# A change to a kernel

A Trainium2 kernel in raw Bass. Each change is traced through the code before it is run; then its result is given, and at the end why.

## The inputs

From the reference program:

~~~python
D_MODEL = 1024
BATCH = 1
SEQ = 1024
DEPTH = 1
DEC_BATCH = 8
DEC_SEQ = 1
PAST_LEN = 2048
PAGE_SIZE = 128
N_HEADS = 8
HEAD_DIM = 64
N_KV_HEADS = 2
GROUP = N_HEADS // N_KV_HEADS
ROT_DIM = HEAD_DIM // 4
ROPE_THETA = 500000.0
CMP_BLOCK = 32
CMP_STRIDE = 16
CMP_HIDDEN = 64
SEL_BLOCK = 64
N_SEL = 16
SEL_FORCE = 1.0e6
WINDOW = 512
Q_BLOCK = 128
D_RNN = D_MODEL
RNN_BLOCKS = 8
RNN_BW = D_RNN // RNN_BLOCKS
CONV_W = 4
RG_C = 8.0
N_EXPERTS = 64
TOP_K = 6
D_EXPERT = 256
D_SHARED = 256
ROUTED_SCALE = 2.5
MOE_BLOCK = 128
DN_ALPHA = (2.0 * DEPTH) ** 0.25
DN_BETA = (8.0 * DEPTH) ** -0.25
LN_EPS = 1e-5
Q_WIDTH = N_HEADS * HEAD_DIM
KV_WIDTH = 2 * N_KV_HEADS * HEAD_DIM
IN_SPLITS = (Q_WIDTH, KV_WIDTH, KV_WIDTH, KV_WIDTH, 3 * N_HEADS, D_RNN, D_RNN, D_MODEL, D_MODEL)
N_IN = sum(IN_SPLITS)
F32 = jnp.float32
kernel_name = 'hybrid_nsa_rglru_moe_deepnorm_step'
~~~

The reference program's inputs, by name, type and shape:

~~~text
x_prompt: float32 [1, 1024, 1024]
x_sample: float32 [8, 1, 1024]
cache_cmp_kv: float32 [1, 160, 128, 2, 2, 64]
cache_sel_kv: float32 [1, 160, 128, 2, 2, 64]
cache_win_kv: float32 [1, 8, 512, 2, 2, 64]
state_conv: float32 [1, 8, 3, 1024]
state_rnn: float32 [1, 8, 1024]
page_table: int32 [8, 16]
w_in: float32 [1, 1024, 5400]
conv_w: float32 [1, 4, 1024]
conv_b: float32 [1, 1024]
w_rg_a: float32 [1, 8, 128, 128]
b_rg_a: float32 [1, 1024]
w_rg_i: float32 [1, 8, 128, 128]
b_rg_i: float32 [1, 1024]
lru_lambda: float32 [1, 1024]
cmp_pos_k: float32 [1, 32, 64]
cmp_pos_v: float32 [1, 32, 64]
w_cmp_k1: float32 [1, 32, 64, 64]
w_cmp_k2: float32 [1, 64, 64]
w_cmp_v1: float32 [1, 32, 64, 64]
w_cmp_v2: float32 [1, 64, 64]
w_branch_attn: float32 [1, 512, 1024]
w_branch_rnn: float32 [1, 1024, 1024]
w_out: float32 [1, 1024, 1024]
ln1_g: float32 [1, 1024]
ln1_b: float32 [1, 1024]
w_router: float32 [1, 1024, 64]
router_bias: float32 [1, 64]
w_exp_gate: float32 [1, 64, 1024, 256]
w_exp_up: float32 [1, 64, 1024, 256]
w_exp_down: float32 [1, 64, 256, 1024]
w_sh_gate: float32 [1, 1024, 256]
w_sh_up: float32 [1, 1024, 256]
w_sh_down: float32 [1, 256, 1024]
ln2_g: float32 [1, 1024]
ln2_b: float32 [1, 1024]
~~~

## The kernel

This version passes the check below. Parts that the changes do not touch are left out, as marked.

~~~python
from contextlib import ExitStack
import numpy as np
import concourse.bass as bass
from concourse import mybir
F32 = mybir.dt.float32
I32 = mybir.dt.int32
U32 = mybir.dt.uint32
ALU = mybir.AluOpType
ACT = mybir.ActivationFunctionType
AX = mybir.AxisListType.X
P = 128
D = 1024
KT = D // P
# ... lines 14 to 101 left out
def attention_plan():
    units, per, qk, rel = [], {}, 0, 0
    G, lo = 0, 0
    for i in range(7, -1, -1):
        units.append(dict(i=i, kind="c", n=2, group=None, after=None))
        for j in range(4):
# ... lines 108 to 112 left out
            for p, (kind, c, t0, n) in enumerate(parts):
# ... lines 114 to 145 left out
def build(nc, a, o, x1_dram, y_dram):
    ctx = ExitStack()
    with ctx:
        arena = ctx.enter_context(nc.sbuf_tensor("arena", [P, 52736], F32))
# ... lines 150 to 276 left out
        s124 = [[at(20480, 4, P), at(20992, 4, P), at(21504, 4, P)], [at(22016, 4, P), at(41104, 4, P), at(41616, 4, P)]]
        OPERAND = {"wb": (RT, 4, [at(42400 + 2064 * m, 4, HT) for m in range(3)]),
                   "wa": (AT, 2, [at(48592 + 1032 * m, 2, HT) for m in range(3)]),
                   "in": (xT, 4, [at(12256, 4, HT), at(14320, 4, HT), at(50592, 4, HT)])}
        assert E0 + 8256 + 2 * NTOK == 41104
        def quarter(x, h, j):
            return x[:, h * HT + j * QT:h * HT + (j + 1) * QT]
        def quarters(x, j):
            return x.rearrange("p (t j c) -> p t j c", t=2, j=2)[:, :, j, :]
        x1T = at(4000, KT, NTOK)
        x1tok = at(12256, NT, D)
        xr = at(21472, 2, D)
        lnw = at(25568, 4, D)
        st = at(29664, 2, 16)
        wout = at(42400, KT, D)
        assert E0 == 30784 and E0 + 8256 + 3 * NTOK <= 42400
        wrt = at(29760, KT, NE)
        wsg = at(39040, KT, DE)
        wsu = at(50592, KT, DE)
        wsd = at(48192, 2, D)
        shT = at(21472, 2, NTOK)
        sil = at(41088, NTOK)
        HA = 23536
        sc = at(HA, NT, NE)
        Mm = at(HA + 576, NT, NE)
        idxf = at(HA + 1152, NT, 8)
        rb = at(HA + 1224, NE)
        selv = at(HA + 1288, NE)
        sel8 = at(HA + 1352, 8)
        wk = at(HA + 1360, 8)
        oh = at(HA + 1368, TOPK, NE)
        tmp6 = at(30272, TOPK, NE)
        tabf = at(30272, 2, P)
        cnt = at(45120, NT, NE)
        cum = at(45696, NT + 1, NE)
        pos = at(46336, NT, NE)
        lift = at(46912, NT, NE)
        nbl, cs, base, step8, ebase = (at(50240 + NE * k, NE) for k in range(5))
        ridx = at(42120, NE)
        dstf = at(42184, TOPK)
        blkf = at(42192, NT, 2, 8)
        tabb = at(42340, 4)
        at_row = at(45120, 2, TOPK, P)
        at_blk = at(46656, 2, TOPK, P)
        assert HA + 1368 + 384 <= 25568
        wex = arena[:, 30784:38976].rearrange("p (h s k n) -> p h s k n", h=2, s=2, k=KT)
        wexd = at(38976, 2, 2, D)
        up_w = [wex[:, :, 0], wex[:, :, 1], at(4000, 2, KT * DE).rearrange("p h (k n) -> p h k n", k=KT), at(12256, 2, KT * DE).rearrange("p h (k n) -> p h k n", k=KT)]
        down_w = [wexd[:, 0], wexd[:, 1], at(8096, 2, D), at(16352, 2, D)]
        s_set = [sem(f"wset{w}") for w in range(4)]
        xg = at(43072, 2, D)
        xgT = at(45120, 2, KT, P)
        hsl = at(47168, 2, DE)
        hh_ = at(47680, 2, DE)
        hT = at(48192, 2, 2, P)
        ysb = at(48704, 2, D)
        ACC0 = 16
        ACC = [ACC0, ACC0 + NTOK]
        y_rows = y_dram.rearrange("b p d -> (b p) d")[0:ACC0 + 2 * NTOK, :]
        acc_rows = [y_rows[r0:r0 + NTOK, :] for r0 in ACC]
        other = at(30784, NT, D)
        wtab = y_dram.rearrange("b p d -> (b p d) ()")[0:NTOK * 8, :]
        assert NTOK * 8 <= ACC0 * D
        pgidx = isb("pgidx", [P, BD])
        i8 = isb("i8", [P, 8], U32)
        dsti = isb("dsti", [P, 2, TOPK])
        rowb = isb("rowb", [P, 2, 8])
        slotall = isb("slotall", [P, P])
        tokall = isb("tokall", [P, P])
        idxs = isb("idxs", [P, 2])
        dsts = isb("dsts", [P, 2])
        izero = isb("izero", [P, 3])
        pause = isb("pause", [P, 2])
        blke = isb("blke", [1, P])
        nblk = isb("nblk", [1, 4])
        widx = rowb[:, 0, 0:2]
        wrow = at(29700, 2)
        met = [sem("pe_met"), sem("act_met"), sem("dve_met")]
        s_load = [sem(f"load{k}") for k in range(5)]
        s_const = s_load[4]
        Y_IN = {m: (s_load[k], (48, 48, 48, 64, 80)[k]) for k, m in enumerate((0, 1, 2, 4, 6))}
        s_x = [sem(f"x_in{k}") for k in range(4)]
        s_xin = s_x[2:4]
        s_wta = sem("wta_in")
        s_wtb = sem("wtb_in")
        cmpc_mm = sem("cmpc_mm")
        cmpc_ev = sem("cmpc_ev")
        x_turned = sem("x_turned")
        xT_ready = sem("xT_ready")
        tok_mm = sem("tok_mm")
        tok_ev = sem("tok_ev")
        rope_done = sem("rope_done")
        tok_turned = sem("tok_turned")
        tokT_ready = sem("tokT_ready")
        out_done = sem("out_done")
        s_w1 = sem("w1_in")
        cmp_mm = sem("cmp_mm")
        cmp_ev = sem("cmp_ev")
        qk_done = sem("qk_done")
        mx_done = sem("mx_done")
        exp_done = sem("exp_done")
        coef_done = sem("coef_done")
        scale_done = sem("scale_done")
        pt_done = sem("pt_done")
        pt_ev = [sem("pt_ev0"), sem("pt_ev1")]
        pv_done = sem("pv_done")
        o_ev = sem("o_ev")
        rel_done = sem("rel_done")
        fall_done = sem("fall_done")
        for name in ("gu_mm", "gu_free", "xg", "xgT_mm", "xgT_ev", "yd", "ix", "pg"):
            sem(name + "0"), sem(name + "1")
        for name in ("y_mm", "y_ev", "y_ev2", "hT_mm", "hT_ev", "sl_done"):
            sem(name)
        block = ctx.enter_context(nc.Block())
        PC = 8
        CT_BANKS = (5, 0, 6)
        WIN_AT = {2: (0, 1, 2), 3: (3, 4, 5), 4: (6, 7)}
        ct_at = {}
        for b in range(BD):
            for u in range(8):
                ct_at["c", b, u] = len(ct_at)
                if u in (3, 5, 7) and (u - 3) // 2 < len(WIN_AT.get(b - 1, ())):
                    ct_at["w", WIN_AT[b - 1][(u - 3) // 2]] = len(ct_at)
            if b == 6:
                ct_at["s"], ct_at["p"] = len(ct_at), len(ct_at) + 1
        NCT = len(ct_at)
        CMP_OUT, CMP_S, GROUP, PC_T, CMP_PV = 1, 3, 7, 9, 11
        SEL_U = 4 * BD
        HALF = [slice(0, 32), slice(32, 64)]
        col = [32 * (b % 2) + 8 * (b // 2) for b in range(BD)]
        SEL_BC = [(2 * (m // 8) + m % 2, m % 8 // 2) for m in range(4 * BD)]
        def window_seq(b, u):
            w = WIN_AT.get(b - 1, ())
            return w[(u - 3) // 2] if u in (3, 5, 7) and (u - 3) // 2 < len(w) else None
        GP = [slice(0, 64), slice(64, 128)]
        def rows_of(t):
            return P if t < NT - 1 else BD
        TAIL = [NT - 1] + list(range(NT - 1))
        ORDER = [NT - 1, NT - 2] + list(range(NT - 2))
        CT_AT = {j: 2 * (j - 2) for j in range(2, 6)}
        before = {n: 2 * NT + 3 * (2 + n // 2) + n + (1 if n % 2 == 0 else 3) for n in range(8)}
        ct_bank = [6 + before[n] % 2 for n in range(8)]
        GATE, UP = (2, 3, 1), (4, 5, 0)
        stream = []
        for n in range(KT):
            stream += [("in", C_U + n * P), ("in", C_G + n * P)]
        stream += [("in", C_A), ("in", C_B)]
        stream += [("wb", n * P) for n in range(KT)] + [("wa", n * P) for n in range(KT)]
        for n in range(1, KT):
            stream += [("in", C_A + n * P), ("in", C_B + n * P)]
        RING = 4
        due, filled = [], [0] * RING
        for b, (kind, _) in enumerate(stream):
            filled[b % RING] += 32 if kind == "wa" else 16
            due.append(filled[b % RING])
        s_ring = [sem(f"ring{k}") for k in range(RING)]
        SEL_IN = [(sem("sg0"), 16), (sem("sg1"), 16), (sem("pg0"), 80), (sem("pg1"), 80), (sem("pg0"), 96), (sem("pg1"), 96), (sem("sg0"), 32), (sem("sg1"), 32)]
        w_used = sem("w_used")
        PAIRS = [(2 * KT + 2 + 2 * i, stream[2 * KT + 2 + 2 * i][0]) for i in range(2 * KT - 1)]
        PROD, PEV, ADD = 7, 3, 5
        st_mm = sem("st_mm")
# ... lines 438 to 447 left out
        def _(sp):
            def x_tile(t):
                n = rows_of(t)
                src = a["x_prompt"][t * P:(t + 1) * P, :] if n == P else a["x_sample"]
                sp.dma_start(xin[0:n, t % 4, :], src).then_inc(s_x[t % 4], 16)
            sp.dma_start(ident, a["consts"][:, 0:P]).then_inc(s_load[0], 16)
            x_tile(0)
            for h in range(2):
                sp.dma_start(wta[:, 4 * h:4 * h + 4, 0:KV], a["w_in"][512 * h:512 * h + 512, QW:QW + KV].rearrange("(k p) n -> p k n", p=P)).then_inc(s_wta, 16)
            sp.dma_start(wta[:, :, KV:KV + 24], a["w_in"][:, QW + 3 * KV:TOKW].rearrange("(k p) n -> p k n", p=P)).then_inc(s_wta, 16)
            for t in range(1, 4):
                x_tile(t)
            for k in range(KT):
                sp.dma_start(wtb[:, k, 0:QW], a["w_in"][k * P:(k + 1) * P, 0:QW]).then_inc(s_wtb, 16)
                sp.dma_start(wtb[:, k, QW:QW + 2 * KV], a["w_in"][k * P:(k + 1) * P, QW + KV:QW + 3 * KV]).then_inc(s_wtb, 16)
            for t in range(4, NT):
                sp.wait_ge(x_turned, 2 * (t - 3))
                x_tile(t)
            sp.dma_start(arena[:, P:NCONST], a["consts"][:, P:NCONST]).then_inc(s_const, 16)
            for r in range(8):
                sp.dma_start(pgidx[r::8, :], a["page_table"].rearrange("b j -> j b"), allow_slow_non_contiguous=True).then_inc(sem("ptab_in"), 16)
            sp.wait_ge(x_turned, 2 * NT)
            for kv in range(2):
                w1 = a["w1k" if kv == 0 else "w1v"].rearrange("(m p q) d f -> q m d p f", m=2, p=8, q=2)
                for q in range(2):
                    for m in range(2):
                        sp.dma_start(W1[GP[q], kv, :, m * 64:m * 64 + 64], w1[q, m]).then_inc(s_w1, 16)
                sp.dma_start(W2[0:64, kv, :], a["w2k" if kv == 0 else "w2v"]).then_inc(s_w1, 16)
                for g in range(2):
                    sp.dma_start(crow[64:66, :, kv * P + g * 64:kv * P + g * 64 + 64],
                                 a["posk" if kv == 0 else "posv"].rearrange("(m s) d -> m s d", m=2)).then_inc(s_w1, 16)
            sp.wait_ge(cmpc_ev, 8)
            sp.dma_start(o["cmp_p"].rearrange("(t p) c -> p t c", p=P), kvraw[:, 1:9, 0:KV]).then_inc(out_done, 16)
            sp.wait_ge(out_done, 16)
            sp.dma_start(crow[0:64, :, :].rearrange("p s c -> p (s c)"), o["cmp_p"].rearrange("(n s) c -> n (s c)", s=16)).then_inc(s_w1, 16)
            sp.dma_start(o["win_s"][:, 0:WINDOW - 1, :], a["win"][:, 1:WINDOW, :]).then_inc(out_done, 16)
            sp.dma_start(o["conv_s"][:, 0:2, :], a["state_conv"][:, 1:3, :]).then_inc(out_done, 16)
            sp.wait_ge(rope_done, NT)
            sp.dma_start(o["sel_p"].rearrange("(t p) c -> p t c", p=P), kvraw[:, 1:9, KV:2 * KV]).then_inc(out_done, 16)
            sp.dma_start(o["win_p"].rearrange("(t p) c -> p t c", p=P), kvraw[:, 5:9, 2 * KV:3 * KV]).then_inc(out_done, 16)
            sp.dma_start(o["cmp_s"], kvraw[0:BD, 0, 0:KV]).then_inc(out_done, 16)
            sp.dma_start(o["sel_s"], kvraw[0:BD, 0, KV:2 * KV]).then_inc(out_done, 16)
            sp.dma_start(o["win_s"][:, WINDOW - 1, :], kvraw[0:BD, 0, 2 * KV:3 * KV]).then_inc(out_done, 16)
            for m in met:
                sp.wait_ge(m, 1)
            sp.wait_ge(out_done, 8 * 16)
            for b in range(BD):
                sp.dma_start(wKV[:, b, :, :], a["win"][b].rearrange("(t p) c -> p t c", p=P)).then_inc(sem("win_in"), 16)
            sv = sem("win_in")
            sp.wait_ge(sem("dk2_used"), 16)
            for b in range(2):
                sp.dma_start(early[b], a["w_in"][:, stream[b][1]:stream[b][1] + P].rearrange("(k p) n -> p k n", p=P)).then_inc(s_ring[b], 16)
            sp.wait_ge(sem("dk2_used"), 24)
            sp.dma_start(wra, a["w_rg_a"].rearrange("n c d -> c n d")).then_inc(sv, 16)
            sp.dma_start(wri, a["w_rg_i"].rearrange("n c d -> c n d")).then_inc(sv, 16)
            sp.dma_start(vrows[0:24], a["state_conv"].rearrange("b r (k c) -> (b r) k c", c=P)).then_inc(sv, 16)
            sp.dma_start(vrows[24:32], a["state_rnn"].rearrange("b (k c) -> b k c", c=P)).then_inc(sv, 16)
            sp.dma_start(vrows[32:36], a["conv_w"].rearrange("r (k c) -> r k c", c=P)).then_inc(sv, 16)
            for k, nm in enumerate(("conv_b", "b_rg_a", "b_rg_i", "lru_lambda")):
                sp.dma_start(vrows[36 + k:37 + k], a[nm].rearrange("r (k c) -> r k c", c=P)).then_inc(sv, 16)
            sp.wait_ge(sem("dk2_used"), SEL_U + 1)
            for b, (kind, c0) in enumerate(stream):
                if b < 2:
                    continue
                if b >= RING:
                    held = (b - RING - PAIRS[0][0]) // 2
                    sp.wait_ge(*((st_mm, 2 * PROD * (held + 1)) if held >= 0 else (w_used, b - RING + 1)))
                s = b % RING
                if kind == "wa":
                    for g in range(2):
                        sp.dma_start(ring[GP[g], s, 0:4, :],
                                     a["w_branch_attn"].rearrange("(g j d) n -> g d j n", g=2, j=4)[g, :, :, c0:c0 + P]).then_inc(s_ring[s], 16)
                else:
                    w = a["w_in"] if kind == "in" else a["w_branch_rnn"]
                    sp.dma_start(ring[:, s, :, :], w[:, c0:c0 + P].rearrange("(k p) n -> p k n", p=P)).then_inc(s_ring[s], 16)
                if b == 2 * KT + RING - 1:
                    sp.wait_ge(sem("vec_ev"), 3)
                    wide = lambda x: x.rearrange("r (k c) -> r k c", c=P)
                    sp.dma_start(wide(o["conv_p"]), orows[0:3]).then_inc(out_done, 16)
# ... lines 527 to 536 stand in the diff
                t = TAIL[m]
                n = rows_of(t)
                src = a["x_prompt"][t * P:(t + 1) * P, :] if n == P else a["x_sample"]
                sp.dma_start(xr[0:n, m % 2, :], src).then_inc(s_xin[m % 2], 16)
            x_in(0)
            x_in(1)
            for k, nm in enumerate(("ln1_g", "ln1_b", "ln2_g", "ln2_b")):
                sp.dma_start(lnw[:, k, :], a[nm].broadcast_to([P, D])).then_inc(sem("wrt_in"), 16)
            sp.dma_start(wrt, a["w_router"].rearrange("(k p) n -> p k n", p=P)).then_inc(sem("wrt_in"), 16)
            sp.dma_start(rb, a["router_bias"].broadcast_to([P, NE])).then_inc(sem("wrt_in"), 16)
            sp.dma_start(wsg, a["w_sh_gate"].rearrange("(k p) n -> p k n", p=P)).then_inc(s_load[3], 16)
            sp.dma_start(wsu, a["w_sh_up"].rearrange("(k p) n -> p k n", p=P)).then_inc(s_load[3], 16)
            for m, t in enumerate(TAIL):
                n = rows_of(t)
                if m + 2 < NT:
                    sp.wait_ge(sem("xr_used"), m + 1)
                    x_in(m + 2)
                sp.wait_ge(sem("x1_done"), m + 1)
                sp.dma_start(x1_dram[t * P:t * P + n, :], x1tok[0:n, t, :]).then_inc(sem("x1_out"), 16)
            sp.wait_ge(sem("mix_mm"), NT)
            sp.dma_start(wsd, a["w_sh_down"].rearrange("(k p) n -> p k n", p=P)).then_inc(s_load[2], 16)
            def gate_up_in(w, x):
                for h, name in enumerate(("w_exp_gate", "w_exp_up")):
                    sp.dma_start(up_w[w][:, h].rearrange("p k n -> p (k n)"),
                                 a[name][bass.ds(x, 1), :, :].rearrange("u (p k) n -> (u p) (k n)", p=P)).then_inc(s_set[w], 16)
            def down_in(w, x):
                sp.dma_start(down_w[w].rearrange("p k n -> p (k n)"),
                             a["w_exp_down"][bass.ds(x, 1), :, :].rearrange("u (p k) n -> (u p) (k n)", p=P)).then_inc(s_set[w], 16)
            for w in range(2):
                gate_up_in(w, w)
            sp.wait_ge(sem("held"), 4)
            for t in range(NT):
                n = rows_of(t)
                sp.dma_start(acc_rows[1][t * P:t * P + n, :], xg[0:n, 0, :]).then_inc(sem("set_out"), 16)
            sp.wait_ge(sem("M_done"), NT)
            sp.dma_start(wtab[0:SEQ * 8, :].rearrange("(t p k) o -> p t (k o)", p=P, k=8), wfin[:, 0:NT - 1, :]).then_inc(sem("set_out"), 16)
            sp.dma_start(wtab[SEQ * 8:NTOK * 8, :].rearrange("(p k) o -> p (k o)", k=8), wfin[0:BD, NT - 1, :]).then_inc(sem("set_out"), 16)
            sp.wait_ge(sem("shT_done"), 2)
            down_in(0, 0)
            sp.wait_ge(sem("sh_mm"), 4)
            gate_up_in(2, 2)
            down_in(2, 2)
            sp.wait_ge(sem("table_step"), 4)
            down_in(1, 1)
            for t in range(NT):
                n = rows_of(t)
                sp.wait_ge(sem("acc_done"), t + 1)
                sp.dma_start(acc_rows[0][t * P:t * P + n, :], x1tok[0:n, t, :]).then_inc(sem("x1_out"), 16)
            blocks = sp.value_load(nblk[0:1, 0:1], min_val=NE, max_val=NBLK)
            landed = [sp.value_load(nblk[0:1, 1 + s:2 + s], min_val=8 * NE, max_val=8 * NBLK) for s in range(2)]
            sp.wait_ge(sem("x1_out"), 32 * NT)
            gate_up_in(3, 3)
            down_in(3, 3)
            def spare_in(q, w):
                x = sp.value_load(blke[0:1, bass.ds(q * 4 + w, 1)], min_val=0, max_val=NE - 1)
                sp.wait_ge(sem(f"gu_mm{w % 2}"), q * 2 + w // 2)
                gate_up_in(w, x)
                sp.wait_ge(sem("y_mm"), q * 4 + w - 1)
                down_in(w, x)
            with sp.Fori(1, NE // 4) as q:
                for p in range(2):
                    experts = [sp.value_load(blke[0:1, bass.ds(q * 4 + 2 * p + s, 1)], min_val=0, max_val=NE - 1) for s in range(2)]
                    for s, x in enumerate(experts):
                        sp.wait_ge(sem(f"gu_mm{s}"), q * 2 + p)
                        gate_up_in(2 * p + s, x)
                    for s, x in enumerate(experts):
                        sp.wait_ge(sem("y_mm"), q * 4 + 2 * p + s - 1)
                        down_in(2 * p + s, x)
            for lo, hi in SPARE:
                with sp.If(blocks > 2 * lo):
                    with sp.Fori(lo // 2, hi // 2) as q:
                        with sp.If(q * 4 < blocks):
                            spare_in(q, 0)
                            with sp.If(q * 4 + 1 < blocks):
                                spare_in(q, 1)
                                with sp.If(q * 4 + 2 < blocks):
                                    spare_in(q, 2)
                                    with sp.If(q * 4 + 3 < blocks):
# ... lines 615 to 618 left out
            for (m, (s, _)), hi in zip(Y_IN.items(), list(Y_IN)[1:] + [NT]):
# ... lines 620 to 631 left out
        def _(pe):
# ... lines 633 to 705 left out
            pe.wait_ge(s_load[0], 16)
# ... lines 707 to 975 left out
            def product(b, bank, rhs, kts):
                w = early[b] if b < 2 else ring[:, b % RING]
                pe.wait_ge(s_ring[b % RING], due[b])
# ... lines 979 to 1014 left out
                        ins = pv(b, PTb[:, t, col[b]:col[b] + 8], v, last=t == NPG - 1)
            E.do(ins, sem("dk2_used"))
            pe.wait_ge(sem("vec_ev"), 1)
            product(1, 3, xT, KT)
            pe.wait_ge(sem("win_read"), 2)
            for h4 in range(2):
                ins = turn(PS[:, 6, h4 * P:(h4 + 1) * P], ob[:, h4 * P:(h4 + 1) * P], P)
            E.do(ins, sem("dt_done"))
            for n in range(KT):
                if n:
                    pe.wait_ge(sem("r_ev"), n)
                    product(2 * n, 0, xT, KT)
                    pe.wait_ge(sem("i_ev"), n)
                    product(2 * n + 1, 3, xT, KT)
                    pe.wait_ge(sem("stg_done"), n)
                    if n > 1:
                        pe.wait_ge(sem("stg_ev"), n - 1)
                    E.do(turn(PS[0:20, 6, 0:P], stg[:, :], P), sem("stg_T"))
                pe.wait_ge(sem("xc_done"), n + 1)
                for c in range(3):
                    ins = mm(PS[:, c, 0:CH], wra[:, n, :], xc[:, c * CH:(c + 1) * CH], start=True, stop=True)
                E.do(ins, sem("r_mm"))
                pe.wait_ge(sem("g_ev"), n + 1)
                for c in range(3):
                    ins = mm(PS[:, 3 + c, 0:CH], wri[:, n, :], xc[:, c * CH:(c + 1) * CH], start=True, stop=True)
                E.do(ins, sem("i_mm"))
            def pair(i):
                b, kind = PAIRS[i]
                rhs, kh, (t2, t3, t4) = OPERAND[kind]
                w1, w2 = ring[:, b % RING], ring[:, (b + 1) % RING]
                s1, s2, s4 = s124[i % 2]
                def prod(bank, lhs, l0, right, r0, c0, first):
                    for k in range(kh):
                        ins = mm(PS[:, bank, 0:QT], lhs[:, l0 + k, :], right[:, r0 + k, c0:c0 + QT],
                                 start=first and k == 0, stop=k == kh - 1, skip_group_check=True)
                    return ins
                for j in range(2):
                    u, bank, c0 = 2 * i + j, 4 * j, j * QT
                    c1 = HT + c0
                    if j == 0:
                        pe.wait_ge(s_ring[b % RING], due[b])
                        pe.wait_ge(s_ring[(b + 1) % RING], due[b + 1])
                    if i:
                        pe.wait_ge(st_ev, PEV * (u - 1))
                        pe.wait_ge(st_cb, ADD * (u - 2) + 1)
                    elif j == 0:
                        pe.wait_ge(sem("stg_done"), KT)
                        pe.wait_ge(sem("sg_done"), 1)
                    else:
                        pe.wait_ge(sem("sg_done"), 2)
                    E.do(prod(bank, w1, 0, rhs, 0, c0, True), st_mm)
                    E.do(prod(bank + 1, w1, kh, rhs, kh, c0, True), st_mm)
                    pe.wait_ge(sem("t_done"), T_AT[kind] + j + 1)
                    pe.wait_ge(sem("s_done"), i + 1)
                    if i:
                        pe.wait_ge(st_cb, ADD * (u - 1))
                    elif j == 0:
                        pe.wait_ge(sem("sg_done"), 2)
                    else:
                        pe.wait_ge(sem("stg_ev"), KT)
                    E.do(prod(bank + 2, s1, 0, rhs, 0, c1, True), st_mm)
                    pe.wait_ge(st_ev, PEV * u + 1)
                    E.do(prod(bank, s2, 0, t2, 0, c0, False), st_mm)
                    E.do(prod(bank + 3, w2, 0, t3, 0, c0, True), st_mm)
                    pe.wait_ge(st_ev, PEV * u + 2)
                    E.do(prod(bank + 2, s4, 0, rhs, kh, c1, False), st_mm)
                    pe.wait_ge(st_cb, ADD * u + 2)
                    ins = prod(bank + 3, w2, kh, t4, 0, c0, False)
                    E.do(ins, st_mm)
            pe.wait_ge(sem("r_ev"), KT)
            product(2 * KT, 0, xT, KT)
            pe.wait_ge(sem("i_ev"), KT)
            product(2 * KT + 1, 3, xT, KT)
            pe.wait_ge(sem("stg_done"), KT)
            pe.wait_ge(sem("stg_ev"), KT - 1)
            E.do(turn(PS[0:20, 6, 0:P], stg[:, :], P), sem("stg_T"))
            E.meet()
# ... lines 1092 to 1098 stand in the diff
                n = rows_of(t)
                pe.wait_ge(sem("x1_done"), m + 1)
                for hf in range(2):
                    gi = 2 * m + hf
                    if gi >= 2:
                        pe.wait_ge(sem("x1T_ev"), gi - 1)
                    for k in range(4):
                        ins = turn(PS[:, 4 + gi % 2, k * P:k * P + n], x1tok[0:n, t, (hf * 4 + k) * P:(hf * 4 + k + 1) * P], n)
                    E.do(ins, sem("x1_T"))
            def logits(m):
                t = TAIL[m]
                n = rows_of(t)
                if m == 0:
                    pe.wait_ge(sem("wrt_in"), 96)
                pe.wait_ge(sem("x1T_ev"), 2 * m + 2)
                if m >= 2:
                    pe.wait_ge(sem("lg_ev"), m - 1)
                for k in range(KT):
                    ins = mm(PS[0:n, 6 + m % 2, 0:NE], x1T[:, k, t * P:t * P + n], wrt[:, k, :], start=k == 0, stop=k == KT - 1)
                E.do(ins, sem("lg_mm"))
            def shared(hb, banks, w, c, k0=0, k1=KT):
                for k in range(k0, k1):
                    ins = mm(PS[:, banks[c], 0:CH], w[:, k, hb * P:(hb + 1) * P], x1T[:, k, c * CH:(c + 1) * CH], start=k == 0, stop=k == KT - 1)
                if c == 2:
                    E.do(ins, sem("sh_mm"))
            for k in range(KT):
                if k == KT - 1:
                    pe.wait_ge(sem("mg_done"), 2 * KT - 1)
                for q in range(4):
                    ins = mm(PS[32 * q:32 * q + BD, 0, 0:256], mT[:, k, SEQ:NTOK], wout[:, k, q * 256:(q + 1) * 256], start=k == 0, stop=k == KT - 1, skip_group_check=True)
            E.do(ins, sem("mix_mm"))
            for m in range(1, NT):
                t = TAIL[m]
                if m >= 2:
                    pe.wait_ge(sem("xr_used"), m - 1)
                for c in range(2):
                    for k in range(KT):
                        ins = mm(PS[:, 2 * (m % 2) + c, :], mT[:, k, t * P:(t + 1) * P], wout[:, k, c * 512:(c + 1) * 512], start=k == 0, stop=k == KT - 1)
                        if c and k == 3:
                            turn_x1(m - 1)
                    if c == 0 and m >= 2:
                        logits(m - 2)
                E.do(ins, sem("mix_mm"))
            logits(NT - 2)
            pe.wait_ge(s_load[3], 32)
            pe.wait_ge(sem("xr_used"), NT - 1)
            shared(0, GATE, wsg, 0)
            shared(0, GATE, wsg, 1, 0, 4)
            turn_x1(NT - 1)
            shared(0, GATE, wsg, 1, 4, KT)
            logits(NT - 1)
            pe.wait_ge(sem("x1T_ev"), 2 * NT)
            pe.wait_ge(sem("xr_used"), NT)
            shared(0, GATE, wsg, 2)
            def per_tile(bank, lhs):
                M2 = Mm.rearrange("p t e -> p (t e)")
                mm(PS[:, bank, :], lhs, M2[:, 0:512], start=True, stop=True)
                E.do(mm(PS[:, bank + 1, 0:NE], lhs, M2[:, 512:576], start=True, stop=True), sem("table_mm"))
            def hot(t):
                n = rows_of(t)
                pe.wait_ge(sem("hot_done"), t + 1)
                for k in range(TOPK):
                    ins = mm(PS[:, 6, 0:P], at_row[0:n, t % 2, k, :], at_blk[0:n, t % 2, k, :], start=t == 0 and k == 0, stop=t == NT - 1 and k == TOPK - 1)
                E.do(ins, sem("hot_mm"))
            def shared_down(t):
                n = rows_of(t)
                if t >= 2:
                    pe.wait_ge(sem("acc_done"), t - 1)
                for c in range(2):
                    for hb in range(2):
                        ins = mm(PS[0:n, 2 * (t % 2) + c, :], shT[:, hb, t * P:t * P + n], wsd[:, hb, c * 512:(c + 1) * 512], start=hb == 0, stop=hb == 1)
                E.do(ins, sem("shd_mm"))
            pe.wait_ge(sem("M_done"), NT)
            per_tile(4, const("ones"))
            pe.wait_ge(sem("lg_ev"), NT)
            per_tile(6, const("before"))
            pe.wait_ge(sem("cnt_ev"), 1)
# ... lines 1176 to 1188 left out
            pe.wait_ge(s_load[2], 16)
# ... lines 1190 to 1277 left out
            for t in range(NT):
                m, n = t, rows_of(t)
                if m in Y_IN:
                    pe.wait_ge(*Y_IN[m])
                if m >= 4:
                    pe.wait_ge(sem("normed"), m - 3)
                for c in range(2):
                    for k, rows in enumerate((x1tok, other)):
# ... lines 1286 to 1288 left out
        def _(act):
# ... lines 1290 to 1521 left out
            for i in range(2 * KT - 1):
                d1, d2 = targets(i)
                for j in range(2):
                    u, bank = 2 * i + j, 4 * j
                    act.wait_ge(st_mm, PROD * u + 1)
# ... lines 1527 to 1529 left out
                    act.wait_ge(st_mm, PROD * u + 3)
                    E.do(copy(quarter(d2, 1, j), PS[:, bank + 2, 0:QT]), st_ev)
                    act.wait_ge(st_mm, PROD * u + 4)
# ... lines 1533 to 1621 left out
        def _(dve):
# ... lines 1623 to 1901 left out
                    src = PS[GP[g], 6, 0:2 * P].rearrange("p (s q r) -> p r s q", s=2, q=4)[:, 4 * g:4 * g + 4, :, :]
                    E.step(V.tensor_copy(AT[GP[g], :, SEQ:NTOK].rearrange("p j (s q) -> p j s q", s=2), src))
            for n in range(KT):
                E.step(V.tensor_copy(ucs[:, :, 0:3], vec[:, n, 0:24].rearrange("p (b r) -> p b r", b=BD)))
                dve.wait_ge(sem("u_ev"), n + 1)
                if n:
                    dve.wait_ge(sem("i_mm"), n)
                cw = lambda k: vec[:, n, 32 + k:33 + k]
                E.do(ts(xc[:, 0:SEQ], ucb[:, 0:SEQ], cw(0), vec[:, n, 36:37], ALU.mult, ALU.add))
                E.step(ts(xc[:, SEQ:NTOK], ucs[:, :, 0], cw(0), vec[:, n, 36:37], ALU.mult, ALU.add))
                for k in range(1, 4):
                    E.do(stt(xc[:, 0:SEQ], ucb[:, k:k + SEQ], cw(k), xc[:, 0:SEQ], ALU.mult, ALU.add))
                    E.step(stt(xc[:, SEQ:NTOK], ucs[:, :, k], cw(k), xc[:, SEQ:NTOK], ALU.mult, ALU.add))
                if n:
                    dve.wait_ge(sem("stg_T"), n)
                E.do(V.tensor_copy(stg[:, 0:3], ucb[:, 1024:1027]))
                E.step(V.tensor_copy(stg[:, 3:11], ucs[:, :, 3]), sem("xc_done"))
                if n == 0:
                    decode_out()
                dve.wait_ge(sem("a_done"), n + 1)
                E.step(ts(vv, th, 1.0, None, ALU.add))
                E.step(V.reciprocal(vv, vv))
                E.step(stt(vv, th, 2.0, vv, ALU.mult, ALU.mult), sem("v_done"))
                E.step(tt(ii, ii, xc, ALU.mult))
                dve.wait_ge(sem("sq_done"), n + 1)
                E.step(tt(ii, ii, vv, ALU.mult))
                E.do(V.tensor_tensor_scan(hs[:, 0:SEQ], aa[:, 0:SEQ], ii[:, 0:SEQ], 0.0, ALU.mult, ALU.add))
                E.step(tt(hs[:, SEQ:NTOK], aa[:, SEQ:NTOK], vec[:, n, 24:32], ALU.mult))
                E.step(tt(hs[:, SEQ:NTOK], hs[:, SEQ:NTOK], ii[:, SEQ:NTOK], ALU.add))
                E.do(V.tensor_copy(stg[:, 11:20], hs[:, SEQ - 1:NTOK]))
                E.step(tt(RT[:, n, :], hs, gg[:, n % 2, :], ALU.mult), sem("stg_done"))
            def right_sums(kind, j):
                x, kh, (t2, t3, t4) = OPERAND[kind]
                c0, c1 = slice(j * QT, (j + 1) * QT), slice(HT + j * QT, HT + (j + 1) * QT)
                b11, b12, b21, b22 = x[:, 0:kh, c0], x[:, 0:kh, c1], x[:, kh:2 * kh, c0], x[:, kh:2 * kh, c1]
                E.step(tt(t3[:, :, c0], b22, b12, ALU.subtract))
                E.step(tt(b12, b12, b11, ALU.subtract))
                E.step(tt(t2[:, :, c0], b22, b12, ALU.subtract))
                E.step(tt(t4[:, :, c0], b21, t2[:, :, c0], ALU.subtract), sem("t_done"))
            def left_sums(i):
                b, kind = PAIRS[i]
                kh = OPERAND[kind][1]
                w1, w2 = ring[:, b % RING], ring[:, (b + 1) % RING]
                s1, s2, s4 = (s[:, 0:kh, :] for s in s124[i % 2])
                if i >= 2:
                    dve.wait_ge(st_mm, 2 * PROD * (i - 1))
                else:
                    dve.wait_ge(w_used, b - 2)
                dve.wait_ge(s_ring[b % RING], due[b])
                dve.wait_ge(s_ring[(b + 1) % RING], due[b + 1])
                E.step(tt(s1, w2[:, 0:kh, :], w2[:, kh:2 * kh, :], ALU.add))
                E.step(tt(s2, s1, w1[:, 0:kh, :], ALU.subtract))
                E.do(tt(w2[:, 0:kh, :], w1[:, 0:kh, :], w2[:, 0:kh, :], ALU.subtract))
                E.step(tt(s4, w1[:, kh:2 * kh, :], s2, ALU.subtract), sem("s_done"))
            def combine(i, j):
                d1, d2 = targets(i)
                u, bank = 2 * i + j, 4 * j
                dve.wait_ge(st_mm, PROD * u + 2)
                dve.wait_ge(st_ev, PEV * u + 1)
                E.do(tt(quarter(d1, 0, j), PS[:, bank + 1, 0:QT], quarter(d1, 0, j), ALU.add), st_cb)
                dve.wait_ge(st_mm, PROD * u + 5)
                dve.wait_ge(st_ev, PEV * u + 2)
                E.do(tt(quarter(d2, 1, j), PS[:, bank + 3, 0:QT], quarter(d2, 1, j), ALU.add), st_cb)
                dve.wait_ge(st_mm, PROD * u + 7)
                dve.wait_ge(st_ev, PEV * u + 3)
                E.do(tt(quarter(d2, 0, j), PS[:, bank + 3, 0:QT], quarter(d1, 1, j), ALU.add), st_cb)
                dve.wait_ge(st_cb, ADD * u + 2)
                E.do(tt(quarter(d2, 1, j), quarter(d2, 1, j), quarter(d1, 1, j), ALU.add), st_cb)
                E.step(tt(quarter(d1, 1, j), PS[:, bank + 2, 0:QT], quarter(d1, 1, j), ALU.add), st_cb)
            def merge(ya, yb, ga, gb):
                E.do(tt(ya, ya, ga, ALU.mult))
                E.step(tt(yb, yb, gb, ALU.mult))
                E.step(tt(yb, yb, ya, ALU.add), sem("mg_done"))
            right_sums("wb", 0)
            left_sums(0)
            right_sums("wb", 1)
            E.meet()
            for i in range(2 * KT - 1):
# ... lines 1980 to 1989 stand in the diff
                        merge(quarters(RT[:, n, :], j), quarters(mT[:, n, :], j), quarters(sg[:, 0, :], j), quarters(sg[:, 1, :], j))
                if i == 0:
                    dve.wait_ge(out_done, 12 * 16)
                    right_sums("wa", 0)
                    right_sums("wa", 1)
                if i == 4:
                    dve.wait_ge(sem("sg_done"), 2)
                    merge(RT[:, 0, :], mT[:, 0, :], sg[:, 0, :], sg[:, 1, :])
            E.meet()
            def stats(y, s):
                E.do(V.bn_stats(s[:, 0:6], y[:, 0:512]))
                E.step(V.bn_stats(s[:, 6:12], y[:, 512:1024]))
                E.step(V.bn_aggr(s[:, 12:14], s[:, 0:12]))
                E.step(ts(s[:, 13:14], s[:, 13:14], EPS, None, ALU.add), sem("var_done"))
            def choose(t):
                n = rows_of(t)
                dve.wait_ge(sem("lg_ev"), TAIL.index(t) + 1)
                E.step(tt(selv[0:n, :], sc[0:n, t, :], rb[0:n, :], ALU.add))
                E.step(V.max(sel8[0:n, :], selv[0:n, :]))
                E.step(V.max_index(i8[0:n, :], sel8[0:n, :], selv[0:n, :]))
                E.step(V.tensor_copy(idxf[0:n, t, :], i8[0:n, :]))
                one_hot(t)
                E.do(V.tensor_reduce(Mm[0:n, t, :], oh[0:n, :, :].rearrange("p k e -> p e k"), AX, ALU.add))
                E.step(tt(tmp6[0:n, :, :], oh[0:n, :, :], sc[0:n, t:t + 1, :].broadcast_to([n, TOPK, NE]), ALU.mult))
                E.step(V.tensor_reduce(wfin[0:n, t, 0:TOPK], tmp6[0:n, :, :], AX, ALU.add))
                E.step(V.tensor_reduce(wk[0:n, 0:1], wfin[0:n, t, 0:TOPK], AX, ALU.add))
                E.step(V.reciprocal(wk[0:n, 1:2], wk[0:n, 0:1]))
                E.step(ts(wfin[0:n, t, 0:TOPK], wfin[0:n, t, 0:TOPK], wk[0:n, 1:2], ROUTED_SCALE, ALU.mult, ALU.mult), sem("M_done"))
            def one_hot(t):
                n = rows_of(t)
                E.step(tt(oh[0:n, :, :], const("exp", n).unsqueeze(1).broadcast_to([n, TOPK, NE]),
                          idxf[0:n, t, 0:TOPK].unsqueeze(2).broadcast_to([n, TOPK, NE]), ALU.is_equal))
            E.do(V.memset(Mm[:, NT - 1, :], 0.0))
            E.step(V.memset(wfin.rearrange("p t k -> p (t k)"), 0.0))
            for m, t in enumerate(TAIL):
                n = rows_of(t)
                y, s = x1tok[0:n, t, :], st[0:n, m % 2, :]
                dve.wait_ge(sem("mix_mm"), m + 1)
                dve.wait_ge(s_xin[m % 2], 32 + 16 * (m // 2 + 1))
                if m == 0:
                    dve.wait_ge(sem("mix_ev"), 1)
                    E.step(stt(y, xr[0:n, 0, :], ALPHA, y, ALU.mult, ALU.add), sem("xr_used"))
                else:
                    E.step(stt(y.rearrange("p (a b) -> p a b", a=2), xr[0:n, m % 2, :].rearrange("p (a b) -> p a b", a=2), ALPHA,
                               PS[0:n, 2 * (m % 2):2 * (m % 2) + 2, :], ALU.mult, ALU.add), sem("xr_used"))
                stats(y, s)
                if m == 0:
                    dve.wait_ge(sem("wrt_in"), 96)
                E.step(stt(y, y, s[:, 12:13], lnw[0:n, 0, :], ALU.subtract, ALU.mult))
                dve.wait_ge(sem("std_done"), m + 1)
                E.step(V.reciprocal(s[:, 15:16], s[:, 14:15]))
                E.do(stt(y, y, s[:, 15:16], lnw[0:n, 1, :], ALU.mult, ALU.add), sem("x1_done"))
                if m == 1:
                    dve.wait_ge(sem("wrt_in"), 96)
                if m >= 1:
                    choose(TAIL[m - 1])
            choose(TAIL[NT - 1])
            dve.wait_ge(sem("cnt_ev"), 1)
            E.do(V.memset(cum[:, 0, :], 0.0))
            E.step(ts(ebase, const("exp"), 128.0, None, ALU.mult))
            for t in range(NT):
                E.step(tt(cum[:, t + 1, :], cum[:, t, :], cnt[:, t, :], ALU.add))
            total = cum[:, NT, :]
            E.step(ts(nbl, total, 128.5, None, ALU.is_gt))
            for k in range(2, 9):
                E.step(stt(nbl, total, 128.0 * k + 0.5, nbl, ALU.is_gt, ALU.add))
            E.step(V.tensor_tensor_scan(cs, const("ones")[:, 0:NE], nbl, 0.0, ALU.mult, ALU.add))
            E.step(tt(base, cs, nbl, ALU.subtract))
            E.step(ts(base, base, float(NE - 1), 128.0, ALU.add, ALU.mult))
            E.step(tt(step8, base, ebase, ALU.subtract))
            dve.wait_ge(sem("table_mm"), 2)
            E.do(tt(pos[:, 0:8, :], cum[:, 0:8, :], PS[:, 6, :].rearrange("p (t e) -> p t e", e=NE), ALU.add))
            E.step(tt(pos[:, 8, :], cum[:, 8, :], PS[:, 7, 0:NE], ALU.add), sem("rank_done"))
            E.step(stt(lift, pos, 127.5, step8.unsqueeze(1).broadcast_to([P, NT, NE]), ALU.is_gt, ALU.mult))
            E.step(tt(pos, pos, lift, ALU.add))
            E.step(tt(pos, pos, ebase.unsqueeze(1).broadcast_to([P, NT, NE]), ALU.add))
            def hidden(hb):
# ... lines 2067 to 2171 left out
        def _(pool):
# ... lines 2173 to 2180 left out
            for k, u in enumerate(UNITS):
# ... lines 2182 to 2291 left out
def kernel(**inputs):
# ... lines 2293 to 2307 left out
    for name in ("w_in", "conv_w", "w_rg_a", "w_rg_i", "w_branch_attn", "w_branch_rnn", "w_out", "w_router",
# ... lines 2309 to 2325 left out
~~~

## The check

Each version is built for the chip and then run in the instruction-level simulator with its race detector on. The run must end, and the outputs must be finite and agree with the reference within bounds. A version can fail by a data race, a semaphore race, a deadlock, NaN or inf, wrong values, a read of memory that it has not written, or a refusal by the build. The simulator fills memory that was never written with NaN and refuses most reads of bytes that still belong to an earlier tile. The race detector takes semaphore waits and drains, with what follows from them, as order. Queue order serves between TensorE's matmuls and transposes, except in the row-tile case below; on another engine it does not order a compute instruction's write after an earlier compute instruction's read, whatever the distance. It also counts as data races, when nothing orders them, two engines on one PSUM bank and 32-partition quadrant, reads included; two matmuls from different row tiles of one tiling mode into one bank and quadrant; and two Pool instructions in which different Q7 cores both read or both write the same 16 partitions, the cores being counted from each operand's start partition. A wait on an engine's compute instruction covers its earlier compute instructions. Most reads of SBUF or PSUM bytes last written under another tensor's name are refused, padding included.

## Change 1, to the kernel above

~~~diff
--- before.py
+++ after.py
@@ -527,10 +527,10 @@
                     sp.dma_start(wide(o["conv_s"][:, 2, :]), orows[3:11]).then_inc(out_done, 16)
                     sp.dma_start(wide(o["rnn_p"]), orows[11:12]).then_inc(out_done, 16)
                     sp.dma_start(wide(o["rnn_s"]), orows[12:20]).then_inc(out_done, 16)
-                if b == PAIRS[8][0] + RING:
+                if PAIRS[8][0] + RING <= b < PAIRS[8][0] + RING + KT and b % 2:
                     sp.wait_ge(out_done, 12 * 16)
-                    sp.wait_ge(st_mm, 2 * PROD * 8)
-                    sp.dma_start(wout, a["w_out"].rearrange("(k p) n -> p k n", p=P)).then_inc(s_load[1], 16)
+                    w0 = b - PAIRS[8][0] - RING - 1
+                    sp.dma_start(wout[:, w0:w0 + 2, :], a["w_out"][w0 * P:(w0 + 2) * P, :].rearrange("(k p) n -> p k n", p=P)).then_inc(s_load[1], 16)
             for m in met:
                 sp.wait_ge(m, 3)
             def x_in(m):
@@ -1092,7 +1092,7 @@
             for i in range(2 * KT - 1):
                 pair(i)
             E.arrive()
-            pe.wait_ge(s_load[1], 16)
+            pe.wait_ge(s_load[1], 64)
             pe.wait_ge(sem("mg_done"), 2 * KT - 2)
             def turn_x1(m):
                 t = TAIL[m]
@@ -1980,10 +1980,10 @@
                 if i == 8:
                     right_sums("in", 0)
                     right_sums("in", 1)
-                if i < 2 * KT - 2:
-                    left_sums(i + 1)
                 for j in range(2):
                     combine(i, j)
+                    if j == 0 and i < 2 * KT - 2:
+                        left_sums(i + 1)
                     if i >= 8:
                         n = i - 7
                         dve.wait_ge(sem("sg_done"), 2 + 2 * (i - 8) + j + 1)
~~~

### Trace

1. The hunks, in order.
 - SP stream loop: the single `wout` DMA at `b == PAIRS[8][0] + RING` becomes several two-row DMAs on odd `b`. The wait `st_mm, 2 * PROD * 8` goes, `out_done` 192 stays, and each DMA adds 16 to `s_load[1]`.
 - PE: `pe.wait_ge(s_load[1], 16)` becomes 64.
 - DVE: `left_sums(i + 1)` moves from before `combine(i, 0)` to after it. It touches `s124`, `ring`, `s_done`, and waits on `st_mm`, `s_ring` and `w_used`.

2. Trip count of the new DMAs. `stream` has 16 + 2 + 16 + 14 = 48 entries. `PAIRS[8][0]` = 18 + 16 = 34, so the range is 38 <= b < 46 and the odd values are 39, 41, 43, 45. `w0 = b - 39` gives 0, 2, 4, 6. Rows 0 to 1023 of `w_out` land in `wout[:, 0:8, :]`, each row pair once. Shapes match: [128, 2, 1024] on both sides. Four DMAs make 64, which is what PE now awaits.

3. Does removing the `st_mm` 112 wait expose the old contents? `wout` spans 42400 to 50592. The "wb" sums occupy 42400 to 48592 and the "wa" sums 48592 to 51688, read by pairs 0 to 7, that is up to `st_mm` 112. The "in" sums end at 16384 or start at 50592, so they lie outside. At b = 39, `held = (39 - 4 - 18) // 2` = 8, so SP has already waited for `st_mm` 14 * 9 = 126. That covers 112, and later trips wait for at least as much. The ring lines close this place.

4. Does `out_done` 192 still count the right DMAs? Printed increments: `cmp_p` 1, two copies 3, five outputs 8, four at b = 19 making 12. The repeated wait is met once and stays met.

5. Could the move of `left_sums` deadlock? In `pair(i)`, PE waits for `s_done` i + 1. For i = 0 that comes from `left_sums(0)` before the loop; for i = 1 from `left_sums(1)` after `combine(0, 0)`. `combine(i, 0)` needs `st_mm` up to 14i + 7, which PE produces in the j = 0 half of `pair(i)`, needing only `s_done` i + 1. Middle trip i = 5: `left_sums(6)` waits `st_mm` 14 * 5 = 70, the end of pair 4, already passed. Its ring slot b = 30 is loaded once `held` = 4 gives `st_mm` 70. Last trip: i = 13 produces sums for 14, and i = 14 produces none. No cycle.

6. Does the move collide in memory? `left_sums(i + 1)` writes `s124[(i + 1) % 2]`, last read by pair i - 1, whose end it awaits for i >= 1; for i = 0 the set is fresh and `w_used` 18 is awaited. The in-place `w2` is the ring slot of pair i + 1, which PE reads only after `s_done`. The j = 1 half of pair i uses the other set. Nothing here.

7. Who else uses `s_load[1]`? `Y_IN = {m: (s_load[k], (48, 48, 48, 64, 80)[k]) ...}` maps m = 1 to (`s_load[1]`, 48). Check against three of the other entries: `s_load[0]` holds 16 from `ident`, `s_load[2]` 16 from `wsd`, `s_load[3]` 32 from `wsg` and `wsu`, with thresholds 48, 48, 64. So each of these three is the earlier count plus 32 for the final loads. For `s_load[1]` the earlier count was 16; it is now 64. The `Y_IN` line is not in the diff.

8. Follow the final PE loop. At m = 0 it waits `s_load[0]` 48. At m = 1, `pe.wait_ge(*Y_IN[m])` asks `s_load[1] >= 48`, met since the `wout` wait for 64. PE then goes on to read tile 1 through `(x1tok, other)`. The SP loop over `Y_IN.items()` that fills them on `s` is partly left out, but its threshold shows the count it was meant to add. The m = 1 loads are separate DMAs on another semaphore from m = 0, and completion is not FIFO per issuing engine according to the Trainium skill's DMA page. No other printed wait covers them: `normed` begins at m = 4.

9. Weighing. The new `wout` writes and the DVE move are ordered. The stale threshold 48 leaves PE's reads of tile 1 unordered with the DMA writes to the same SBUF bytes on every schedule, and all those bytes lie in `arena`, which was written earlier. The forecast is a data race on `x1tok` or `other`; wrong values would be its consequence.

Verdict before the run: it fails with a data race (chance of passing: 4 in 100).

### Result

The version failed with a data race.

~~~text
RaceCondition: Single-core race (core 0)
READ(arena) without proper synchronization with prior op WRITE(arena) that updates load1 to 80, but this READ only waited on load1 >= 64. The prior op is SDMA packets on HWDGE queue of SP (qSPDynamicHW) engines 0,1,2,3,4,5,6,7,8,9,10,11,12,13,14,15 (#386 on engine 0).
Prior Instruction I-851 :  SP DMACopy out=[dt.float32@arena_set+13280:[[52736, 128], [1, 1024]]] in=[dt.float32@expert_rows_set+147456:[[1024, 128], [1, 1024]]] queue=qSPDynamicHW mode=Copy oob_is_err=True cce_op=AluOpType.bypass single_packet=False ant_dge_precooked=True  update:S[load1]+=16
Current Instruction I-7589 :  PE Matmult wait:S[load1]>=48 out=[dt.float32@PS_set+1024:[[4096, 128], [1, 512]]] in=[dt.float32@arena_set+13280:[[52736, 128], [1, 512]], dt.float32@arena_set:[[52736, 128], [1, 128]]] start_tensor_calc=True stop_tensor_calc=False tile_size=(128, 128) tile_position=(0, 0) 
~~~

## Trying a fix

Step 7 found this fault and step 8 its reader. The message's `wait:S[load1]>=48` is the unchanged `Y_IN` threshold for m = 1; 64 is what the four `wout` DMAs leave, and 80 is where the write of 1024 columns at 13280, tile 1 of `x1tok`, brings it. The threshold must be 64 + 32 = 96.

~~~diff
--- before.py
+++ after.py
@@ -355,5 +355,5 @@
         s_load = [sem(f"load{k}") for k in range(5)]
         s_const = s_load[4]
-        Y_IN = {m: (s_load[k], (48, 48, 48, 64, 80)[k]) for k, m in enumerate((0, 1, 2, 4, 6))}
+        Y_IN = {m: (s_load[k], (48, 96, 48, 64, 80)[k]) for k, m in enumerate((0, 1, 2, 4, 6))}
         s_x = [sem(f"x_in{k}") for k in range(4)]
         s_xin = s_x[2:4]
~~~

With 96 the PE wait at m = 1 covers all six increments of 16: four of `wout` and likely two final loads, as the old 16 + 32 = 48 suggests. A left-out line that adds a different number would deadlock or race. The other entries keep their earlier counts. Steps 3, 5 and 6 found the early `wout` writes and the moved `left_sums` ordered, so a hidden second fault is the smaller risk. Chance of passing: 88 in 100.

The patched version passed the check.

The run bears out 96 as the threshold for m = 1. The patched version was not run on a chip. The forecast's two final loads rested on left-out lines and were marked as likely; the pass agrees with them. The patch cures the fault: PE now waits for the loads it lacked, and the split of `wout` and the moved `left_sums` both stay, with nothing given up. No other `Y_IN` entry needs mending.

## Why change 1 failed

The deciding rule comes from the Trainium skill's DMA page: only a DMA's full increment means that its data has landed. On a semaphore shared by several DMAs, a threshold therefore has to include every earlier increment. In the passing kernel the single `wout` DMA gave 16, so the old threshold left 32 for the final loads to supply.

The results on a chip could be wrong too (not run): PE could multiply bytes that the load has not replaced, and that region served as `up_w[3]`, so they may be expert weights.

The trace in hindsight. The forecast before the run was right, by the right cause. Step 7 decided it and step 8 carried it to PE's read.

Step 5 is false where PE's j = 0 half is said to run "needing only `s_done` i + 1": it also waits on `s_ring`, `st_ev`, `st_cb`, `t_done` and, for i = 0, `stg_done` and `sg_done`. The no-cycle finding stands, since the patched version keeps the move and passes. Step 6's "the set is fresh" for i = 0 is a guess from unprinted history. Step 1's "two-row" and step 2's "row pair" are wrong in unit: each DMA loads two slices of 128 rows, 256 rows of `w_out`; the coverage of rows 0 to 1023 stands.

The other counts recheck: DMAs at b = 39, 41, 43, 45; `held` 8 and 126; `out_done` 192. The pass settles the findings of steps 3 to 6 for the simulator.

To carry over. When a change alters what earlier DMAs add to a semaphore, as splitting one into several does, recompute every later threshold on that semaphore, including those kept in a table such as `Y_IN`, and not only the wait next to the change.
